# A change to a kernel

A Trainium2 kernel in Tile. Each change is traced through the code before it is run; then its result is given, and at the end why.

## The inputs

From the reference program:

~~~python
D_MODEL = 1024
BATCH = 1
SEQ = 256
DEPTH = 2
HEAD_DIM = 64
RET_HEADS = 4
FOX_HEADS = 4
RWKV_HEADS = 4
RET_W = RET_HEADS * HEAD_DIM
FOX_W = FOX_HEADS * HEAD_DIM
RWKV_W = RWKV_HEADS * HEAD_DIM
RET_CHUNK = 128
FOX_BLOCK = 128
ROPE_BASE = 10000.0
DECAY_LORA = 64
AAA_LORA = 64
GATE_LORA = 128
N_BRANCH = 3
D_FF = -(-(8 * D_MODEL) // (3 * 256)) * 256
NORM_EPS = 1e-6
RET_GN_EPS = 1e-5
RWKV_GN_EPS = 64e-5
RET_COLS = 4 * RET_W
FOX_COLS = 3 * FOX_W + FOX_HEADS
RWKV_COLS = 3 * RWKV_W + DECAY_LORA + AAA_LORA + GATE_LORA
GATE_COLS = N_BRANCH * D_MODEL
IN_COLS = RET_COLS + FOX_COLS + RWKV_COLS + GATE_COLS
kernel_name = "hybrid_retention_fox_rwkv7_gated_block"
_drawn_inputs = setup_inputs
def setup_inputs(seed: int = 0) -> dict:
    key = jax.random.key(seed)
    ks = jax.random.split(key, 32)
    f32 = jnp.float32
    nrm = lambda k, shape, s: (jax.random.normal(k, shape, f32) * s)
    L, D = DEPTH, D_MODEL
    return {
        "x": nrm(ks[0], (BATCH, SEQ, D), 1.0),
        "mix_norm": 1.0 + nrm(ks[1], (L, D), 0.02),
        "w_in": nrm(ks[2], (L, D, IN_COLS), D ** -0.5),
        "ret_gn": 1.0 + nrm(ks[3], (L, RET_W), 0.02),
        "fox_q_norm": 1.0 + nrm(ks[4], (L, HEAD_DIM), 0.02),
        "fox_k_norm": 1.0 + nrm(ks[5], (L, HEAD_DIM), 0.02),
        "fox_f_bias": 2.0 + nrm(ks[6], (L, FOX_HEADS), 0.5),
        "rwkv_mu": jax.random.uniform(ks[7], (L, RWKV_COLS), f32),
        "rwkv_w0": nrm(ks[8], (L, RWKV_W), 0.5),
        "rwkv_w2": nrm(ks[9], (L, DECAY_LORA, RWKV_W), 0.1),
        "rwkv_a0": nrm(ks[10], (L, RWKV_W), 0.1),
        "rwkv_a2": nrm(ks[11], (L, AAA_LORA, RWKV_W), 0.1),
        "rwkv_g2": nrm(ks[12], (L, GATE_LORA, RWKV_W), GATE_LORA ** -0.5),
        "rwkv_k_k": 0.85 + nrm(ks[13], (L, RWKV_W), 0.02),
        "rwkv_k_a": 1.0 + nrm(ks[14], (L, RWKV_W), 0.02),
        "rwkv_r_k": nrm(ks[15], (L, RWKV_W), 0.1),
        "rwkv_gn": 1.0 + nrm(ks[16], (L, RWKV_W), 0.02),
        "p_ret": nrm(ks[17], (L, RET_W, D), RET_W ** -0.5),
        "p_fox": nrm(ks[18], (L, FOX_W, D), FOX_W ** -0.5),
        "p_rwkv": nrm(ks[19], (L, RWKV_W, D), RWKV_W ** -0.5),
        "w_out": nrm(ks[20], (L, D, D), D ** -0.5),
        "ffn_norm": 1.0 + nrm(ks[21], (L, D), 0.02),
        "w_gate_up": nrm(ks[22], (L, D, 2 * D_FF), D ** -0.5),
        "w_down": nrm(ks[23], (L, D_FF, D), D_FF ** -0.5),
    }
def setup_inputs(seed=0):
    import zlib
    import numpy as np
    out = dict(_drawn_inputs(seed))
    spreads = {}
    factors = {'ret_gn': 6.434,
     'fox_q_norm': 8.0,
     'fox_k_norm': 8.0,
     'rwkv_k_k': 64.0,
     'rwkv_k_a': 5.611,
     'rwkv_gn': 6.255,
     'ffn_norm': 4.565}
    for name, (base, spread) in spreads.items():
        noise = np.random.default_rng([zlib.crc32(name.encode()), seed]).standard_normal(out[name].shape)
        drawn = base * np.exp(spread * noise) if base else spread * noise
        out[name] = __import__('jax').numpy.asarray(drawn.astype(out[name].dtype))
    for name, factor in factors.items():
        out[name] = (out[name] * factor).astype(out[name].dtype)
    return out
~~~

## The kernel

This version passes the check below. Parts that the changes do not touch are left out, as marked.

~~~python
from contextlib import ExitStack
import numpy as np
import concourse.bass as bass
import concourse.tile as tile
from concourse import mybir
F32 = mybir.dt.float32
F32R = mybir.dt.float32r
AF = mybir.ActivationFunctionType
ALU = mybir.AluOpType
AX = mybir.AxisListType
P = 128
T = 256
DM = 1024
KT = DM // P
DEPTH = 2
HD = 64
DFF = 2816
FT = DFF // P
C = 64
NC = T // C
B = 32
# ... lines 22 to 27 stand in the diff
    d = {}
    d["ident"] = np.eye(P, dtype=f)
    d["bones"] = (p[:, None] // HD == p[None, :] // HD).astype(f)
    d["sel"] = (p[:, None] // HD == np.arange(2)[None, :]).astype(f)
    t = np.arange(T)
    d["tri"] = np.stack([(p[:, None] + P * s) <= t[None, :] for s in range(2)], 1).astype(f)
    half = HD // 2
    inv = (10000.0 ** (-np.arange(half, dtype=f) / half)).astype(f)
    ang = (t.astype(f)[None, :] * inv[p % half][:, None]).astype(f)
    d["cos"] = np.cos(ang).astype(f)
    d["sin"] = (np.sin(ang) * np.where(p % HD < half, -1.0, 1.0)[:, None]).astype(f)
    lg = np.log1p(-np.exp2(-5.0 - np.arange(4, dtype=np.float64)))
    dist = t[None, None, :] - p[:, None, None]
    m = np.where(dist >= 0, np.exp(lg[None, :, None] * np.maximum(dist, 0)), 0.0) * HD ** -0.5
    d["retmask"] = m.astype(f)
    causal = np.where(p[None, :] <= p[:, None], 0.0, NEG)
    d["foxmask"] = np.concatenate([np.zeros((P, P)), causal], 1).astype(f)
    d["tinit"] = ((p[:, None, None] // 64) * 8 + np.arange(8)[None, :, None] == np.arange(Q)[None, None, :]).astype(f)
    d["smask"] = np.broadcast_to((np.arange(2 * T) % C != 0).astype(f), (P, 2 * T))
    s = p % C
    tt = np.arange(C)
    d["gmask"] = np.concatenate([s[:, None] <= tt[None, :], s[:, None] < tt[None, :]], 1).astype(f)
    d["nmask"] = ((s[:, None] // Q % 2 == 0) & (tt[None, :] // Q == s[:, None] // Q + 1)).astype(f)
    cols = [1e-6, 1e-6 * 0.5, 1e-5 * 0.5, 64e-5 * 0.5, 1.0, 10 * np.log(2.0), 0.0]
    d["cc"] = np.broadcast_to(np.array(cols, f)[None, :], (P, len(cols)))
    return {k: np.ascontiguousarray(v.reshape(P, -1), dtype=f) for k, v in d.items()}
CONSTS = _consts()
# ... lines 55 to 75 left out
def pack_inputs(inp, depth=DEPTH):
# ... lines 77 to 83 left out
    for l in range(depth):
        fb = np.broadcast_to(f["fox_f_bias"][l][None, :], (P, 4))
# ... lines 86 to 127 left out
class Kernel:
    def __init__(self, ctx, tc, d, depth=DEPTH, debug=None):
# ... lines 130 to 134 left out
        self.raw = e(tc.tile_pool(name="raw", bufs=2))
        self.spl = e(tc.tile_pool(name="spl", bufs=4))
        self.xp = e(tc.tile_pool(name="xp", bufs=4))
        self.ps = e(tc.tile_pool(name="ps", bufs=4, space=bass.MemoryType.PSUM))
# ... lines 139 to 142 left out
        pz = self.ps.tile([P, T], F32, tag="fr", bufs=1, name="pz")
# ... lines 144 to 149 left out
        w0 = self.raw.tile([P, 2080], F32, tag="raw", name=self.nm("raw"))
# ... lines 151 to 178 left out
    def nm(self, s):
        self.uid += 1
        return f"{s}_{self.uid}"
    def blocks(self, src, n, width=P, per=8):
        raw = self.raw.tile([P, 2080], F32, tag="raw", name=self.nm("raw"))
# ... lines 184 to 188 left out
    def piece(self, raw, s, m, width=P):
        nc = self.nc
        r = raw[:, s * width:(s + m) * width]
        hi = self.spl.tile([P, 1040], F32R, tag="whi", name=self.nm("whi"))
# ... lines 193 to 202 left out
    def gemm_pair(self, src, xs, w=None, tag="mm"):
        ps = self.ps.tile([P, 2, T], F32, tag=tag, bufs=4 if tag == "mm" else 2, name=self.nm("mm"))
# ... lines 205 to 213 left out
    def rsqrt(self, pool, tag, ss, scale, eps_half, shape, bufs=None):
# ... lines 215 to 218 left out
        nc.vector.tensor_scalar(out=z, in0=ss, scalar1=0.5 * scale, scalar2=eps_half, op0=ALU.mult, op1=ALU.add)
# ... lines 220 to 223 left out
        nc.vector.scalar_tensor_tensor(out=y, in0=u, scalar=1.5, in1=y, op0=ALU.add, op1=ALU.mult)
# ... lines 225 to 237 left out
    def norm(self, l, gname, raw=None):
# ... lines 239 to 254 left out
    def rstd(self, acc, natural):
        nc = self.nc
        for j in range(4):
# ... lines 258 to 260 left out
            else:
                sq = self.xp.tile([P, 2, T], F32, tag="sq", bufs=1, name=self.nm("sq"))
                nc.scalar.activation(sq, x, AF.Square)
                nc.vector.tensor_tensor(out=acc, in0=acc, in1=sq, op=ALU.add)
        tot = self.xp.tile([P, T], F32, tag="tot", bufs=1, name=self.nm("tot"))
        nc.vector.tensor_tensor(out=tot, in0=acc[:, 0, :], in1=acc[:, 1, :], op=ALU.add)
        pss = self.ps.tile([P, T], F32, tag="fr", bufs=1, name=self.nm("pss"))
# ... lines 268 to 274 left out
            rn = self.rsqrt(self.xp, "rn", pn, 1.0 / DM, 0.5e-6, [P, 2])
        return rstd, rn
    def mm3n(self, out, x, w, s, first, last):
        nc = self.nc
        (wh, wl), (xh, xl) = w, x
        nc.tensor.matmul(out, xh[:, s], wh, start=first, stop=False)
        nc.tensor.matmul(out, xh[:, s], wl, start=False, stop=False)
        nc.tensor.matmul(out, xl[:, s], wh, start=False, stop=last)
    def win(self, l, j, xs):
        return self.gemm_pair(self.d["win"][l, j], xs)
    def gemm_v(self, src, width, xs):
        ps = [self.ps.tile([P, width], F32, tag="mm", name=self.nm("mv")) for _ in range(2)]
        w = self.blocks(src, KT, width=width, per=4)
        for k in range(KT):
            for t in range(2):
                self.mm3n(ps[t], xs[k], w[k], slice(t * P, (t + 1) * P), k == 0, k == KT - 1)
        return ps
    def b2(self, ap):
        return ap.unsqueeze(1).broadcast_to([P, 2, T])
    def layer(self, l):
        tc, nc, d = self.tc, self.nc, self.d
        xs, acc, w = self.norm(l, "mixg", None if l else self.w0)
        with ExitStack() as st:
            e = st.enter_context
            self.big = e(tc.tile_pool(name="big", bufs=1))
            self.t2 = e(tc.tile_pool(name="t2", bufs=13))
            self.sm = e(tc.tile_pool(name="sm", bufs=1))
# ... lines 302 to 308 stand in the diff
                        nc.tensor.transpose(ps[:, i, t * P:(t + 1) * P], self.merged[0, j // 2, t][:, o:o + P], self.c["ident"])
                hi, lo = self.split(self.t2, ps, [P, 2, T], ("t2", "t2"), scale=0.5)
                mx += [(hi[:, i, :], lo[:, i, :]) for i in range(2)]
            for j in range(4):
                ps = self.gemm_pair(d["wo"][l, j], mx)
                x = self.xp.tile([P, 2, T], F32, tag="x", bufs=5, name=self.nm("x"))
                nc.vector.tensor_tensor(out=x, in0=self.xt[j], in1=ps, op=ALU.add)
                self.xt[j] = x
        self.ffn(l)
    def mixers(self, l, xs, acc, w):
        self.y = [None] * 3
        self.merged = []
        self.need = None
        ps = self.gemm_pair(self.d["win"][l, 0], xs, w, tag="rw")
        rstd, rn = self.rstd(acc, True)
        rw = self.rwkv_in(l, xs, rstd, ps)
        clock = {"gemm": 0.0, "rwkv": 0.0}
        run = {"gemm": self.gemms(l, xs, rstd, rn), "rwkv": self.rwkv(l, rw)}
        self.start = []
        def step(n):
            try:
                clock[n] += next(run[n])
            except StopIteration:
                del run[n], clock[n]
            for m, g in self.start:
                run[m], clock[m] = g, clock["gemm"]
            self.start = []
        while run:
            n = min(clock, key=clock.get)
            if n == "gemm" and self.need is not None and self.need in run:
                n = self.need
            step(n)
    def gemms(self, l, xs, rstd, rn):
        nc, d = self.nc, self.d
# ... lines 343 to 355 stand in the diff
        for b in (0, 1, 2):
            for c in range(2):
                ps = [self.ps.tile([P, 512], F32, tag="mm", name=self.nm("mg")) for _ in range(2)]
                for k0 in (0, 4):
                    w = self.blocks(d["wgate"][l, b, c, :, k0 * 512:(k0 + 4) * 512], 4, width=512, per=2)
# ... lines 361 to 367 stand in the diff
                    gates[b, c, t] = g
            if b == 0:
# ... lines 370 to 376 stand in the diff
                for c in range(2):
                    for t in range(2):
                        ps = self.ps.tile([P, 512], F32, tag="mm", name=self.nm("pp"))
                        for k in range(2):
                            self.mm3n(ps, (y[0][:, k, :], y[1][:, k, :]), w[2 * c + k], slice(t * P, (t + 1) * P), k == 0, k == 1)
                        g = gates[bb, c, t]
# ... lines 383 to 390 stand in the diff
        xs, acc, _ = self.norm(l, "ffng")
        hs = []
        with ExitStack() as st:
            e = st.enter_context
            hp = e(tc.tile_pool(name="hp", bufs=1))
            ft = e(tc.tile_pool(name="ft", bufs=3))
            for j in range(FT // 2):
                pg = self.gemm_pair(d["wg"][l, j, 0], xs)
                if j == 0:
                    rstd, _ = self.rstd(acc, False)
                pu = self.gemm_pair(d["wg"][l, j, 1], xs)
                t = ft.tile([P, 2, T], F32, tag="t", name=self.nm("t"))
                nc.vector.tensor_tensor(out=t, in0=pg, in1=self.b2(rstd), op=ALU.mult)
                nc.scalar.activation(t, t, AF.Silu)
                h = ft.tile([P, 2, T], F32, tag="h", name=self.nm("h"))
                nc.vector.tensor_tensor(out=h, in0=t, in1=pu, op=ALU.mult)
                hi, lo = self.split(hp, h, [P, 2, T], (f"hh{j}", f"hl{j}"))
                hs += [(hi[:, i, :], lo[:, i, :]) for i in range(2)]
            for j in range(4):
                ps = self.gemm_pair(d["wd"][l, j], hs)
                t = ft.tile([P, 2, T], F32, tag="t", name=self.nm("t"))
                nc.vector.tensor_tensor(out=t, in0=ps, in1=self.b2(rstd), op=ALU.mult)
                x = self.xp.tile([P, 2, T], F32, tag="x", bufs=5, name=self.nm("x"))
                nc.gpsimd.tensor_tensor(out=x, in0=self.xt[j], in1=t, op=ALU.add)
                self.xt[j] = x
    def t512(self, name, dt=F32):
        return self.t2.tile([P, 2, T], dt, tag="t2", name=self.nm(name))
    def rwkv_in(self, l, xs, rstd, ps):
        nc = self.nc
        rav = self.big.tile([P, 2 * NC, 3 * C], F32, tag="q6", bufs=1, name=self.nm("rav"))
# ... lines 421 to 425 left out
        def mix(j, pj, dd):
            for i in range(2):
                nc.vector.scalar_tensor_tensor(out=dst[j][:, i, :], in0=dd[:, i, :], scalar=self.prm(l, "mu", 2 * j + i),
                                               in1=pj[:, i, 1:], op0=ALU.mult, op1=ALU.add)
        last = None
        for j in range(4):
            if j:
                ps = self.gemm_pair(self.d["win"][l, j], xs, tag="rw" if j == 1 else "mm")
            pj = self.big.tile([P, 2, T + 1], F32, tag="pj", bufs=2, name=self.nm("pj"))
            nc.gpsimd.memset(pj[:, :, 0:1], 0.0)
            nc.vector.tensor_tensor(out=pj[:, :, 1:], in0=ps, in1=self.b2(rstd), op=ALU.mult)
            dd = self.t512("dd")
            nc.gpsimd.tensor_tensor(out=dd, in0=pj[:, :, 0:T], in1=pj[:, :, 1:], op=ALU.subtract)
            if last:
                mix(*last)
            last = j, pj, dd
        mix(*last)
        return r, k, v, wg, rav
    @staticmethod
    def ch(ap):
        return ap.rearrange("p a (c t) -> p (a c) t", t=C)
    def rwkv(self, l, rw):
        nc, c = self.nc, self.c
        r, k, v, wg, rav = rw
        big, sm = self.big, self.sm
        pt = lambda n: self.ps.tile([P, 2, T], F32, tag="rw", bufs=2, name=self.nm(n))
        ch = self.ch
        fl = lambda t: t.rearrange("p a t -> p (a t)")
        xw = sm.tile([P, T], F32, name="xw")
        nc.scalar.activation(xw[:64, :], wg[0:64, 0, :], AF.Tanh)
        sg = sm.tile([P, T], F32, name="sg")
        nc.scalar.activation(sg, wg[:, 1, :], AF.Tanh, scale=0.5)
        nc.vector.tensor_scalar(out=sg, in0=sg, scalar1=0.5, scalar2=0.5, op0=ALU.mult, op1=ALU.add)
# ... lines 459 to 464 stand in the diff
            nc.tensor.matmul(pa[:, i, :], w2a2[64:128, i * P:(i + 1) * P], wg[64:128, 0, :], start=True, stop=True)
        hb = sm.tile([P, 12], F32, name="hb")
        nc.gpsimd.tensor_scalar(out=hb[:, 0:4], in0=self.prm(l, "w0", 0, 4), scalar1=0.5, scalar2=None, op0=ALU.mult)
        nc.gpsimd.tensor_scalar(out=hb[:, 4:6], in0=self.prm(l, "ka", 0, 2), scalar1=0.5, scalar2=None, op0=ALU.mult)
        nc.gpsimd.tensor_scalar(out=hb[:, 6:8], in0=self.prm(l, "ka", 0, 2), scalar1=-0.5, scalar2=1.0, op0=ALU.mult, op1=ALU.add)
        tw, ta = self.t512("tw"), self.t512("ta")
        for i in range(2):
            nc.scalar.activation(tw[:, i, :], pw[:, i, :], AF.Tanh, scale=0.5, bias=hb[:, i:i + 1])
            nc.scalar.activation(ta[:, i, :], pa[:, i, :], AF.Tanh, scale=0.5, bias=hb[:, 2 + i:3 + i])
        pg = pt("pg")
        for i in range(2):
# ... lines 476 to 482 stand in the diff
        nc.sync.dma_start(smask, self.dc("smask"))
        nc.vector.tensor_tensor_scan(out=fl(sc), data0=fl(smask), data1=fl(tw), initial=0.0, op0=ALU.mult, op1=ALU.add)
        pp = big.tile([P, 2 * NC, C + 1], F32, name="pdec")
        nc.gpsimd.memset(pp[:, :, 0:1], 1.0)
# ... lines 487 to 497 stand in the diff
        nc.vector.tensor_scalar(out=m, in0=pss, scalar1=1e-24, scalar2=None, op0=ALU.max)
        nc.scalar.activation(y, m, AF.Ln, scale=float(2.0 ** 20))
        nc.scalar.activation(y, y, AF.Exp, scale=-0.5, bias=self.cc(5))
        nc.scalar.activation(u, y, AF.Square)
# ... lines 502 to 509 stand in the diff
        nc.vector.scalar_tensor_tensor(out=bk[:, :, 0:C], in0=ch(ka), scalar=0.5, in1=ch(pinv), op0=ALU.mult, op1=ALU.mult)
        k2 = self.t512("k2")
        for i in range(2):
            nc.scalar.activation(k2[:, i, :], ta[:, i, :], AF.Identity, scale=hb[:, 4 + i:5 + i], bias=hb[:, 6 + i:7 + i])
        nc.vector.tensor_tensor(out=k2, in0=k2, in1=k, op=ALU.mult)
        nc.vector.tensor_tensor(out=bk[:, :, C:2 * C], in0=ch(k2), in1=ch(pinv), op=ALU.mult)
        nc.vector.tensor_tensor(out=rav[:, :, 0:C], in0=ch(r), in1=pp[:, :, 1:], op=ALU.mult)
        nc.gpsimd.tensor_copy(rav[:, :, 2 * C:], ch(v))
        rs = self.t2.tile([P, 2, NC, C], F32, tag="t2", name=self.nm("rs"))
        r4 = rav.rearrange("p (a c) x -> p a c x", a=2)
# ... lines 520 to 534 stand in the diff
        gg = big.tile([P, NU, 3 * C], F32, name="gg")
        for a in range(2):
            pg2 = [self.ps.tile([P, NC, 2 * C], F32, tag="rw", bufs=2, name=self.nm("pgm")) for _ in range(2)]
            for q in range(NC):
                for h in range(2):
                    nc.tensor.matmul(pg2[h][:, q, :], bk[hs[h], a * NC + q, :], rav[hs[h], a * NC + q, 0:2 * C],
                                     start=True, stop=True)
# ... lines 542 to 548 stand in the diff
            o = b * Q
            nc.sync.dma_start(d1[b].rearrange("u s t -> s u t"), gg[o:o + Q, :, 2 * C + o:2 * C + o + Q])
        lt = big.tile([P, Q, Q], F32, name="lt")
        for g4 in range(2):
            nc.sync.dma_start(lt[g4 * 64:(g4 + 1) * 64].rearrange("p s t -> p (s t)"), d1.rearrange("b u s t -> (b u) (s t)"))
# ... lines 554 to 566 stand in the diff
                ptr = self.ps.tile([P, 2 * NC, 64], F32, tag="rw", bufs=2, name=self.nm("ptr"))
                for q in range(NC):
                    src = bk[:, a * NC + q, :] if which else rav[:, a * NC + q, C:]
                    nc.tensor.transpose(ptr[:, 2 * q:2 * q + 2, :].rearrange("p h d -> p (h d)"), src, idn)
                if which:
                    nc.scalar.copy(gg[:, us, 0:C], ptr)
                else:
                    nc.scalar.copy(ma[0:64, us, C:], ptr[0:64])
                    mean = sm.tile([P, 2 * NC], F32, tag="mean", bufs=2, name=self.nm("mean"))
# ... lines 576 to 589 stand in the diff
            nc.vector.tensor_tensor(out=tmp[:, :, 0:n], in0=ti[:, :, 0:n],
# ... lines 591 to 618 stand in the diff
        px = self.ps.tile([P, NU, B], F32, tag="rw", bufs=2, name=self.nm("px1"))
        for u in range(NU):
            nc.tensor.matmul(px[B:C, u, :], gg[0:B, u, 2 * C + B:], t1[0:B, u, :], start=True, stop=True, tile_position=(0, B))
        nc.scalar.copy(v1[B:C], px[B:C])
        px = self.ps.tile([P, NU, B], F32, tag="rw", bufs=2, name=self.nm("px2"))
# ... lines 624 to 637 stand in the diff
                for h in range(2):
                    u = unit(a, q, h)
                    nc.tensor.matmul(pa[hs[h], q - 1, :], uw[0:64, u, C:], gg[0:64, u, 0:2 * C], start=True, stop=True,
                                     tile_position=(0, h * 64))
# ... lines 642 to 648 stand in the diff
                pS = self.ps.tile([P, 64], F32, tag="rw", bufs=2, name=self.nm("pS"))
                for h in range(2):
                    u = unit(a, q, h)
                    nc.tensor.matmul(pS[hs[h], :], gg[:, u, 0:C], uw[:, u, 0:C], start=True, stop=q == 0,
                                     tile_position=(0, h * 64))
                    if q:
                        nc.tensor.matmul(pS[hs[h], :], ar[hs[h], a, q, 0:C], S[a][q - 1][hs[h], :], start=False, stop=True)
                ns = sm.tile([P, 64], F32, tag="S", bufs=2 * NC - 2, name=self.nm("S"))
                if q == 0:
                    nc.vector.tensor_copy(ns, pS)
                else:
# ... lines 660 to 666 stand in the diff
                for h in range(2):
                    u = unit(a, q, h)
                    nc.tensor.matmul(py[hs[h], a, q, :], uw[:, u, 0:C], gg[:, u, C:2 * C], start=True, stop=q == 0,
# ... lines 670 to 679 stand in the diff
        yn = self.t512("yn")
        for a in range(2):
            nc.vector.scalar_tensor_tensor(out=yn[:, a, :], in0=py[:, a].rearrange("p c t -> p (c t)"),
                                           scalar=self.prm(l, "rgn", a), in1=rsd[:, a, :], op0=ALU.mult, op1=ALU.mult)
        nc.vector.tensor_tensor(out=yn, in0=yn, in1=bon, op=ALU.add)
        nc.vector.tensor_tensor(out=yn, in0=yn, in1=g, op=ALU.mult)
        self.dbg("rwkv", l, yn)
        self.y[2] = self.split(self.t2, yn, [P, 2, T], ("t2", "t2"))
    def fox_in(self, l, xs, rstd, rn, got):
        nc = self.nc
        q, k = self.t512("fq"), self.t512("fk")
        for j, t in ((4, q), (5, k)):
            ps = self.win(l, j, xs)
            nc.vector.tensor_tensor(out=t, in0=ps, in1=self.b2(rstd), op=ALU.mult)
            yield
        pv = self.gemm_v(self.d["wv"][l, :, 0:KT * 260], 260, xs)
        v = self.t512("fv")
        z = self.sm.tile([P, 2, 4], F32, name="fz")
        for t in range(2):
            nc.scalar.activation(v[:, t, :], pv[t][:, 0:256], AF.Copy, scale=rn[:, t:t + 1])
            nc.vector.scalar_tensor_tensor(out=z[:, t, :], in0=pv[t][:, 256:260], scalar=rn[:, t:t + 1],
                                           in1=self.prm(l, "fb", 0, 4), op0=ALU.mult, op1=ALU.add)
        got += [q, k, v, z]
        yield
    def fox(self, l, fx):
        nc, c = self.nc, self.c
        q, k, v, z = fx
        big, sm = self.big, self.sm
        fl = lambda t: t.rearrange("p a t -> p (a t)")
        pt = lambda n, shape: self.ps.tile(shape, F32, tag="fr", bufs=1, name=self.nm(n))
        na, lf = sm.tile([P, 2, 4], F32, name="na"), sm.tile([P, 2, 4], F32, name="lf")
        nc.vector.scalar_tensor_tensor(out=na, in0=z, scalar=-1.0, in1=z, op0=ALU.mult, op1=ALU.min)
# ... lines 712 to 717 stand in the diff
        crow = sm.tile([4, T], F32, name="crow")
# ... lines 719 to 725 stand in the diff
        nc.tensor.matmul(pq[:, 1, :], c["tri"][:, 0, P:T], lf[:, 0, :], start=True, stop=False)
# ... lines 727 to 735 stand in the diff
        gqk = sm.tile([P, 1], F32, name="gqk")
        nc.vector.tensor_tensor(out=gqk, in0=self.prm(l, "fq"), in1=self.prm(l, "fk"), op=ALU.mult)
        nc.vector.scalar_tensor_tensor(out=k, in0=k, scalar=gqk, in1=rk, op0=ALU.mult, op1=ALU.mult)
        sq2 = self.t512("fsq2")
        nc.scalar.activation(sq2, q, AF.Square)
        pn = pt("pn", [P, 2, 2, 2])
        for t in range(2):
            for a in range(2):
# ... lines 744 to 755 stand in the diff
                nc.tensor.matmul(pl[:, 0:n], q[s, a, t * P:(t + 1) * P], k[s, a, 0:n], start=True, stop=True)
                bias = self.sm.tile([P, T], F32, tag="fbias", bufs=2, name=self.nm("fbias"))
                nc.vector.scalar_tensor_tensor(out=bias[:, 0:n], in0=ck[:, h, 0:n], scalar=cq[:, t, h:h + 1],
                                               in1=c["foxmask"][:, T - n:T], op0=ALU.subtract, op1=ALU.add)
                nc.vector.scalar_tensor_tensor(out=lg[:, h, 0:n], in0=pl[:, 0:n], scalar=rq[:, t, a, h % 2:h % 2 + 1],
                                               in1=bias[:, 0:n], op0=ALU.mult, op1=ALU.subtract)
            nmx = sm.tile([P, 4], F32, tag="nmx", bufs=2, name=self.nm("nmx"))
            nc.vector.tensor_reduce(out=nmx, in_=lg[:, :, 0:n], axis=AX.X, op=ALU.max, negate=True)
            sums = sm.tile([P, 4], F32, tag="sums", bufs=2, name=self.nm("sums"))
            for h in range(4):
                nc.scalar.activation(lg[:, h, 0:n], lg[:, h, 0:n], AF.Exp, bias=nmx[:, h:h + 1], accum_out=sums[:, h:h + 1])
            rc = sm.tile([P, 4], F32, tag="rc", bufs=2, name=self.nm("rc"))
            nc.vector.reciprocal(rc, sums)
            for h in range(4):
                nc.vector.tensor_scalar(out=lg[:, h, 0:n], in0=lg[:, h, 0:n], scalar1=rc[:, h:h + 1], scalar2=None, op0=ALU.mult)
            for b in range(t + 1):
                px = self.ps.tile([P, 4, P], F32, tag="fr", bufs=1, name=self.nm("px"))
                for h in range(4):
                    nc.tensor.transpose(px[:, h, :], lg[:, h, b * P:(b + 1) * P], c["ident"])
                if b == 0:
# ... lines 776 to 782 stand in the diff
            vs = slice(h * 64, h * 64 + 64)
            nc.tensor.matmul(py[s, a, 0:P], v[:, 0, vs], pT0[:, h, 0:P], start=True, stop=True)
            nc.tensor.matmul(py[s, a, P:T], v[:, 0, vs], pT0[:, h, P:T], start=True, stop=False)
            nc.tensor.matmul(py[s, a, P:T], v[:, 1, vs], pT1[:, h, :], start=False, stop=True)
        self.dbg("fox", l, py)
# ... lines 788 to 794 stand in the diff
            yield
        g = self.t512("rg")
        ps = self.win(l, 8, xs)
        nc.vector.tensor_tensor(out=g, in0=ps, in1=self.b2(rstd), op=ALU.mult)
        yield
        pv = self.gemm_v(self.d["wv"][l, :, KT * 260:], 256, xs)
        v = self.t2.tile([P, 2, 4, 64], F32, tag="t2", name=self.nm("rv"))
        for t in range(2):
            nc.scalar.activation(v[:, t].rearrange("p h d -> p (h d)"), pv[t], AF.Copy, scale=rn[:, t:t + 1])
        got += [qk, g, v]
        yield
    def ret(self, l, rt):
        nc, c = self.nc, self.c
        qk, g, v = rt
# ... lines 809 to 815 stand in the diff
        cs = self.t512("cs")
        nc.sync.dma_start(cs[:, 0, :], self.dc("cos"))
        nc.sync.dma_start(cs[:, 1, :], self.dc("sin"))
# ... lines 819 to 825 stand in the diff
            nc.vector.scalar_tensor_tensor(out=v[:, t], in0=vm[:, t].unsqueeze(2).broadcast_to([P, 4, 64]),
                                           scalar=-1.0 / HD, in1=v[:, t], op0=ALU.mult, op1=ALU.add)
        sg = self.t512("rsg")
        nc.scalar.activation(sg, g, AF.Tanh, scale=0.5)
# ... lines 830 to 838 stand in the diff
            ps = self.ps.tile([P, 384], F32, tag="fr", bufs=1, name=self.nm("psc"))
            nc.tensor.matmul(ps[:, 0:T], qk[s, 2 + a, 0:P], qk[s, a, :], start=True, stop=True)
# ... lines 841 to 857 stand in the diff
        for a in range(2):
            nc.vector.scalar_tensor_tensor(out=y[:, a, :], in0=y[:, a, :], scalar=gh[:, a:a + 1], in1=rs[:, a, :], op0=ALU.mult, op1=ALU.mult)
        nc.vector.tensor_tensor(out=y, in0=y, in1=g, op=ALU.mult)
        self.dbg("ret", l, y)
        self.y[0] = self.split(self.t2, y, [P, 2, T], ("t2", "t2"))
    def dbg(self, name, l, t):
        ap = self.debug.get((name, l))
        if ap is not None:
            o = self.t512("dbg")
            self.nc.vector.tensor_copy(o, t)
            self.nc.sync.dma_start(ap, o)
    def finish(self):
        for j in range(4):
            self.nc.sync.dma_start(self.d["out"][:, 2 * j:2 * j + 2, :], self.xt[j])
def build(tc, d, depth=DEPTH, debug=None):
    with ExitStack() as ctx:
        k = Kernel(ctx, tc, d, depth, debug)
        for l in range(depth):
            k.layer(l)
        k.finish()
def kernel(**inputs):
    import concourse.bacc as bacc
    from concourse.bass_utils import run_bass_kernel_spmd
    nc = bacc.Bacc("TRN2", target_bir_lowering=False, num_devices=1)
    packed = pack_inputs(inputs)
    arrays, d = {}, {}
# ... lines 884 to 892 left out
~~~

## The check

Each version is built for the chip and then run in the instruction-level simulator with its race detector on. The run must end, and the outputs must be finite and agree with the reference within bounds. A version can fail by a data race, a semaphore race, a deadlock, NaN or inf, wrong values, a read of memory that it has not written, or a refusal by the build. The simulator fills memory that was never written with NaN and refuses most reads of bytes that still belong to an earlier tile. Tile gives a tile its slot at its first write; tiles of one tag take their slots in the order in which the code first writes them, while other ready work may be reordered; a deadlock over slots is found when the kernel is built. The race detector takes semaphore waits and drains, with what follows from them, as order. Queue order serves between TensorE's matmuls and transposes, except in the row-tile case below; on another engine it does not order a compute instruction's write after an earlier compute instruction's read, whatever the distance. It also counts as data races, when nothing orders them, two engines on one PSUM bank and 32-partition quadrant, reads included; two matmuls from different row tiles of one tiling mode into one bank and quadrant; and two Pool instructions in which different Q7 cores both read or both write the same 16 partitions, the cores being counted from each operand's start partition. A wait on an engine's compute instruction covers its earlier compute instructions. Most reads of SBUF or PSUM bytes last written under another tensor's name are refused, padding included.

## Change 1, to the kernel above

~~~diff
--- before.py
+++ after.py
@@ -22,6 +22,7 @@
 Q = 16
 NEG = 1e30
 HALF_EXP = -0.5 * float(np.exp(-0.5))
+PACE = {'gemms0': 6.0, 'gemms1': 6.0, 'gemms2': 0.0, 'gemms3': 6.0, 'gemms4': 0.0, 'gemms5': 6.5, 'rwkv0': 4.0, 'rwkv1': 4.0, 'rwkv2': 4.0, 'rwkv3': 2.0, 'rwkv4': 8.0, 'rwkv5': 6.0, 'rwkv6': 1.0, 'rwkv7': 3.0, 'rwkv8': 6.0, 'rwkv9': 3.0, 'rwkv10': 3.0, 'rwkv11': 2.0, 'rwkv12': 6.0, 'rwkv13': 4.0, 'rwkv14': 4.0, 'rwkv15': 4.0, 'rwkv16': 3.0, 'rwkv17': 1.5, 'rwkv18': 2.0, 'rwkv19': 1.0, 'fox0': 4.0, 'fox1': 4.0, 'fox2': 1.0, 'fox3': 8.0, 'fox4': 10.0, 'ret0': 6.0, 'ret1': 3.0, 'ret2': 4.0, 'ret3': 1.0}
 def _consts():
     p = np.arange(P)
     f = np.float32
@@ -302,7 +303,7 @@
             self.mixers(l, xs, acc, w)
             mx = []
             for j in range(4):
-                ps = self.ps.tile([P, 2, T], F32, tag="mm", name=self.nm("pt"))
+                ps = self.ps.tile([P, 2, T], F32, tag="rw", bufs=2, name=self.nm("pt"))
                 for i in range(2):
                     o = (2 * j + i) % 4 * P
                     for t in range(2):
@@ -343,13 +344,13 @@
         fx = []
         self.need = None
         for _ in self.fox_in(l, xs, rstd, rn, fx):
-            yield 6.0
+            yield PACE["gemms0"]
         self.start.append(("fox", self.fox(l, fx)))
         rt = []
         for _ in self.ret_in(l, xs, rstd, rn, rt):
-            yield 6.0
+            yield PACE["gemms1"]
         self.start.append(("ret", self.ret(l, rt)))
-        yield 0.0
+        yield PACE["gemms2"]
         sc = self.sm.tile([P, 2], F32, name="gsc")
         nc.vector.tensor_scalar(out=sc, in0=rn, scalar1=0.5, scalar2=None, op0=ALU.mult)
         gates = {}
@@ -361,7 +362,7 @@
                     for k in range(4):
                         for t in range(2):
                             self.mm3n(ps[t], xs[k0 + k], w[k], slice(t * P, (t + 1) * P), k0 + k == 0, k0 + k == KT - 1)
-                    yield 6.0
+                    yield PACE["gemms3"]
                 for t in range(2):
                     g = self.big.tile([P, 512], F32, tag="gate", bufs=8, name=self.nm("gate"))
                     nc.scalar.activation(g, ps[t], AF.Tanh, scale=sc[:, t:t + 1])
@@ -370,7 +371,7 @@
                 continue
             for bb in ((0, 1) if b == 1 else (2,)):
                 self.need = ("ret", "fox", "rwkv")[bb]
-                yield 0.0
+                yield PACE["gemms4"]
                 self.need = None
                 y = self.y[bb]
                 w = self.blocks(d["pp"][l, bb], 4, width=512, per=2)
@@ -383,8 +384,8 @@
                         nc.vector.scalar_tensor_tensor(out=g, in0=g, scalar=1.0, in1=ps, op0=ALU.add, op1=ALU.mult)
                         if bb:
                             m = gates[0, c, t]
-                            nc.gpsimd.tensor_tensor(out=m, in0=m, in1=g, op=ALU.add)
-                yield 6.5
+                            (nc.vector if bb == 2 else nc.gpsimd).tensor_tensor(out=m, in0=m, in1=g, op=ALU.add)
+                yield PACE["gemms5"]
         self.merged = gates
     def ffn(self, l):
         tc, nc, d = self.tc, self.nc, self.d
@@ -459,6 +460,7 @@
         lora = self.t512("lora")
         nc.sync.dma_start(fl(lora), self.d["par"][l, :, P_RES:])
         w2a2, g2 = lora[:, 0, :], lora[:, 1, :]
+        yield PACE["rwkv0"]
         pw, pa = pt("pw"), pt("pa")
         for i in range(2):
             nc.tensor.matmul(pw[:, i, :], w2a2[0:64, i * P:(i + 1) * P], xw[0:64, :], start=True, stop=True)
@@ -476,7 +478,7 @@
             nc.tensor.matmul(pg[:, i, :], g2[:, i * P:(i + 1) * P], sg, start=True, stop=True)
         g = self.t512("g")
         nc.scalar.copy(g, pg)
-        yield 4.0
+        yield PACE["rwkv1"]
         nc.vector.tensor_scalar(out=tw, in0=tw, scalar1=1.0, scalar2=None, op0=ALU.add)
         sc = self.t512("sc")
         smask = self.t512("smask")
@@ -487,11 +489,12 @@
         nc.scalar.activation(pp[:, :, 1:], ch(sc), AF.Exp, scale=HALF_EXP)
         pinv = self.t512("pinv")
         nc.scalar.activation(pinv, sc, AF.Exp, scale=-HALF_EXP)
-        yield 4.0
+        yield PACE["rwkv2"]
         kkr, sq = self.t512("kkr"), self.t512("kksq")
         for i in range(2):
             nc.scalar.activation(kkr[:, i, :], k[:, i, :], AF.Identity, scale=self.prm(l, "kk", i))
         nc.scalar.activation(sq, kkr, AF.Square)
+        yield PACE["rwkv3"]
         pss = pt("pss")
         nc.tensor.matmul(fl(pss), c["bones"], fl(sq), start=True, stop=True)
         m, y, u = self.t512("m"), self.t512("y"), self.t512("u")
@@ -502,8 +505,8 @@
         nc.vector.scalar_tensor_tensor(out=u, in0=u, scalar=-0.5, in1=m, op0=ALU.mult, op1=ALU.mult)
         nc.vector.scalar_tensor_tensor(out=y, in0=u, scalar=1.5, in1=y, op0=ALU.add, op1=ALU.mult)
         nc.vector.tensor_tensor(out=kkr, in0=kkr, in1=y, op=ALU.mult)
-        yield 8.0
-        bk = big.tile([P, 2 * NC, 2 * C], F32, tag="q4", bufs=6, name=self.nm("bk"))
+        yield PACE["rwkv4"]
+        bk = big.tile([P, 2 * NC, 2 * C], F32, tag="q4", bufs=7, name=self.nm("bk"))
         nc.vector.scalar_tensor_tensor(out=rav[:, :, C:2 * C], in0=ch(kkr), scalar=-1.0, in1=pp[:, :, 0:C], op0=ALU.mult, op1=ALU.mult)
         ka = self.t512("ka")
         nc.vector.scalar_tensor_tensor(out=ka, in0=ta, scalar=1.0, in1=kkr, op0=ALU.add, op1=ALU.mult)
@@ -520,15 +523,16 @@
         p4 = pp.rearrange("p (a c) x -> p a c x", a=2)
         pend = p4[:, :, 0:NC - 1, C:C + 1].broadcast_to([P, 2, NC - 1, C])
         nc.gpsimd.tensor_tensor(out=rs[:, :, 1:, :], in0=r4[:, :, 1:, 0:C], in1=pend, op=ALU.mult)
-        yield 6.0
+        yield PACE["rwkv5"]
         rkk = self.t512("rkk")
         for i in range(2):
             nc.vector.scalar_tensor_tensor(out=rkk[:, i, :], in0=r[:, i, :], scalar=self.prm(l, "rk", i), in1=k2[:, i, :], op0=ALU.mult, op1=ALU.mult)
+        yield PACE["rwkv6"]
         pb = pt("pb")
         nc.tensor.matmul(fl(pb), c["bones"], fl(rkk), start=True, stop=True)
         bon = self.t512("bon")
         nc.vector.tensor_tensor(out=bon, in0=v, in1=pb, op=ALU.mult)
-        yield 3.0
+        yield PACE["rwkv7"]
         NU = 4 * NC
         unit = lambda a, q, h: (a * NC + q) * 2 + h
         hs = (slice(0, 64), slice(64, P))
@@ -542,7 +546,7 @@
             for h in range(2):
                 nc.vector.tensor_tensor(out=gg[:, unit(a, 0, h):unit(a + 1, 0, 0):2, C:], in0=pg2[h],
                                         in1=c["gmask"].unsqueeze(1).broadcast_to([P, NC, 2 * C]), op=ALU.mult)
-        yield 6.0
+        yield PACE["rwkv8"]
         d1 = self.dr.tile([4, NU, Q, Q], F32, name=f"d1_{l}")
         d2 = self.dr.tile([4, NU, Q, Q], F32, name=f"d2_{l}")
         for b in range(4):
@@ -554,13 +558,13 @@
         nc.gpsimd.memset(lt.rearrange("p s t -> p (s t)")[:, 0:Q * Q:Q + 1], 1.0)
         ti = big.tile([P, 8, Q], F32, name="ti")
         nc.sync.dma_start(ti, self.dc("tinit"))
-        tt = big.tile([P, NU, C], F32, tag="q4", bufs=6, name=self.nm("tt"))
+        tt = big.tile([P, NU, C], F32, tag="q4", bufs=7, name=self.nm("tt"))
         nc.gpsimd.memset(tt[0:C], 0.0)
-        nn = big.tile([P, NU, C], F32, name="nn")
-        nc.gpsimd.tensor_tensor(out=nn[0:C], in0=gg[0:C, :, 2 * C:], in1=c["nmask"][0:C].unsqueeze(1).broadcast_to([C, NU, C]), op=ALU.mult)
         idn = c["ident"]
         ma = big.tile([P, NU, 2 * C], F32, tag="q8", bufs=2, name=self.nm("ma"))
         uw = big.tile([P, NU, 2 * C], F32, tag="q8", bufs=2, name=self.nm("uw"))
+        nn, dn = ma[C:P, :, 0:C], ma[C:P, :, C:]
+        nc.gpsimd.tensor_tensor(out=nn, in0=gg[0:C, :, 2 * C:], in1=c["nmask"][0:C].unsqueeze(1).broadcast_to([C, NU, C]), op=ALU.mult)
         for which in range(2):
             for a in range(2):
                 us = slice(a * 2 * NC, (a + 1) * 2 * NC)
@@ -576,14 +580,14 @@
                     nc.vector.tensor_reduce(out=mean[64:P], in_=ptr[64:P], axis=AX.X, op=ALU.add)
                     nc.vector.scalar_tensor_tensor(out=uw[64:P, us, 0:C], in0=mean[64:P].unsqueeze(2).broadcast_to([64, 2 * NC, 64]),
                                                    scalar=-1.0 / HD, in1=ptr[64:P], op0=ALU.mult, op1=ALU.add)
-            yield 3.0
+            yield PACE["rwkv9"]
         for u0 in range(0, NU, 8):
             pm = self.ps.tile([P, 8, 64], F32, tag="rw", bufs=2, name=self.nm("pm"))
             for u in range(8):
                 nc.tensor.matmul(pm[0:64, u, :], gg[64:P, u0 + u, 2 * C:], uw[64:P, u0 + u, 0:C], start=True, stop=True,
                                  tile_position=(64, 0))
             nc.scalar.copy(ma[0:64, u0:u0 + 8, 0:C], pm[0:64])
-        yield 3.0
+        yield PACE["rwkv10"]
         tmp = big.tile([P, 8, Q], F32, name="ttmp")
         for i in range(1, Q):
             n = i + 1
@@ -591,28 +595,27 @@
                                     in1=lt[:, 0:n, i].unsqueeze(1).broadcast_to([P, 8, n]), op=ALU.mult)
             nc.vector.tensor_reduce(out=ti[:, :, i], in_=tmp[:, :, 0:n], axis=AX.X, op=ALU.add)
             if i % 6 == 0:
-                yield 2.0
+                yield PACE["rwkv11"]
         for g4 in range(2):
             nc.sync.dma_start(d2.rearrange("b u c j -> (b u) c j")[:, g4 * 8:(g4 + 1) * 8, :].rearrange("q c j -> q (c j)"),
                               ti[g4 * 64:(g4 + 1) * 64].rearrange("p c j -> p (c j)"))
         for b in range(4):
             o = b * Q
             nc.sync.dma_start(tt[o:o + Q, :, o:o + Q], d2[b].rearrange("u c j -> c u j"))
-        yield 6.0
+        yield PACE["rwkv12"]
         for u0 in range(0, NU, 8):
             us = slice(u0, u0 + 8)
-            dn = self.t2.tile([P, 8, C], F32, tag="t2", name=self.nm("dn"))
-            nc.vector.transpose(dn[0:C], tt[0:C, us])
+            nc.vector.transpose(dn[:, us], tt[0:C, us])
             px = self.ps.tile([P, 8, C], F32, tag="rw", bufs=2, name=self.nm("pn1"))
             for u in range(8):
-                nc.tensor.matmul(px[0:C, u, :], nn[0:C, u0 + u, :], dn[0:C, u, :], start=True, stop=True)
+                nc.tensor.matmul(px[0:C, u, :], nn[:, u0 + u, :], dn[:, u0 + u, :], start=True, stop=True, tile_position=(C, 0))
             vn = self.t2.tile([P, 8, C], F32, tag="t2", name=self.nm("vn"))
             nc.scalar.copy(vn[0:C], px[0:C])
             px = self.ps.tile([P, 8, C], F32, tag="rw", bufs=2, name=self.nm("pn2"))
             for u in range(8):
                 nc.tensor.matmul(px[0:C, u, :], vn[0:C, u, :], tt[0:C, u0 + u, :], start=True, stop=True)
             nc.vector.tensor_tensor(out=tt[0:C, us], in0=tt[0:C, us], in1=px[0:C], op=ALU.add)
-        yield 4.0
+        yield PACE["rwkv13"]
         t1 = self.t2.tile([P, NU, B], F32, tag="t2", name=self.nm("t1"))
         nc.vector.transpose(t1[0:B], tt[0:B, :, 0:B])
         v1 = self.t2.tile([P, NU, B], F32, tag="t2", name=self.nm("v1"))
@@ -624,14 +627,14 @@
         for u in range(NU):
             nc.tensor.matmul(px[0:B, u, :], v1[B:C, u, :], tt[B:C, u, B:], start=True, stop=True, tile_position=(B, 0))
         nc.scalar.copy(tt[0:B, :, B:], px[0:B])
-        yield 4.0
+        yield PACE["rwkv14"]
         for u0 in range(0, NU, 4):
             pu = self.ps.tile([P, 4, 2 * C], F32, tag="rw", bufs=2, name=self.nm("pu"))
             for u in range(4):
                 nc.tensor.matmul(pu[0:64, u, :], tt[0:64, u0 + u, :], ma[0:64, u0 + u, :], start=True, stop=True)
             nc.scalar.copy(uw[0:64, u0:u0 + 4, :], pu[0:64])
-        yield 4.0
-        ar = big.tile([P, 2, NC, 2 * C], F32, tag="q4", bufs=6, name=self.nm("ar"))
+        yield PACE["rwkv15"]
+        ar = big.tile([P, 2, NC, 2 * C], F32, tag="q4", bufs=7, name=self.nm("ar"))
         for a in range(2):
             pa = self.ps.tile([P, NC - 1, 2 * C], F32, tag="rw", bufs=2, name=self.nm("par"))
             for q in range(1, NC):
@@ -642,7 +645,7 @@
             nc.vector.tensor_tensor(out=ar[:, a, 1:, :], in0=pa, op=ALU.mult,
                                     in1=p4[:, a, 0:NC - 1, C:C + 1].broadcast_to([P, NC - 1, 2 * C]))
         nc.vector.tensor_tensor(out=ar[:, :, 1:, C:], in0=ar[:, :, 1:, C:], in1=rs[:, :, 1:, :], op=ALU.add)
-        yield 3.0
+        yield PACE["rwkv16"]
         S = [[None] * NC for _ in range(2)]
         for q in range(NC - 1):
             for a in range(2):
@@ -660,7 +663,7 @@
                     nc.vector.scalar_tensor_tensor(out=ns, in0=S[a][q - 1], scalar=pp[:, a * NC + q - 1, C:C + 1], in1=pS,
                                                    op0=ALU.mult, op1=ALU.add)
                 S[a][q] = ns
-            yield 1.5
+            yield PACE["rwkv17"]
         py = self.ps.tile([P, 2, NC, C], F32, tag="ry", bufs=1, name=self.nm("py"))
         for q in range(NC):
             for a in range(2):
@@ -670,10 +673,11 @@
                                      tile_position=(0, h * 64))
                     if q:
                         nc.tensor.matmul(py[hs[h], a, q, :], S[a][q - 1][hs[h], :], ar[hs[h], a, q, C:], start=False, stop=True)
-        yield 2.0
+        yield PACE["rwkv18"]
         pyf = py.rearrange("p a c t -> p (a c t)")
         ysq = self.t512("ysq")
         nc.scalar.activation(fl(ysq), pyf, AF.Square)
+        yield PACE["rwkv19"]
         pv = pt("pv")
         nc.tensor.matmul(fl(pv), c["bones"], fl(ysq), start=True, stop=True)
         rsd = self.rsqrt(self.t2, "t2", pv, 1.0 / HD, 0.5 * 64e-5, [P, 2, T])
@@ -712,6 +716,7 @@
         nc.scalar.activation(na, na, AF.Exp)
         nc.scalar.activation(na, na, AF.Ln, bias=self.cc(4))
         nc.vector.scalar_tensor_tensor(out=lf, in0=z, scalar=0.0, in1=na, op0=ALU.min, op1=ALU.subtract)
+        yield PACE["fox0"]
         pc = pt("pc", [P, T])
         for t in range(2):
             nc.tensor.matmul(pc[0:4, :], lf[:, t, :], c["tri"][:, t, :], start=t == 0, stop=t == 1)
@@ -719,7 +724,7 @@
         nc.scalar.copy(crow, pc[0:4, :])
         dc = self.dr.tile([4, T], F32, name=f"dc_{l}")
         nc.sync.dma_start(dc, crow)
-        ck = big.tile([P, 4, T], F32, tag="q4", bufs=6, name=self.nm("ck"))
+        ck = big.tile([P, 4, T], F32, tag="q4", bufs=7, name=self.nm("ck"))
         nc.sync.dma_start(ck.rearrange("p h t -> p (h t)"), dc.rearrange("h t -> (h t)").partition_broadcast(P))
         pq = pt("pcq", [P, 2, 4])
         nc.tensor.matmul(pq[:, 0, :], c["tri"][:, 0, 0:P], lf[:, 0, :], start=True, stop=True)
@@ -727,9 +732,10 @@
         nc.tensor.matmul(pq[:, 1, :], c["tri"][:, 1, P:T], lf[:, 1, :], start=False, stop=True)
         cq = sm.tile([P, 2, 4], F32, name="cq")
         nc.vector.tensor_copy(cq, pq)
-        yield 4.0
+        yield PACE["fox1"]
         sq = self.t512("fsq")
         nc.scalar.activation(sq, k, AF.Square)
+        yield PACE["fox2"]
         pk = pt("pk", [P, 2, T])
         nc.tensor.matmul(fl(pk), c["bones"], fl(sq), start=True, stop=True)
         rk = self.rsqrt(self.t2, "t2", pk, 1.0 / HD, 0.5e-6, [P, 2, T])
@@ -744,12 +750,12 @@
                 nc.tensor.matmul(pn[:, t, a, :], sq2[:, a, t * P:(t + 1) * P], c["sel"], start=True, stop=True)
         rq = self.rsqrt(sm, "rq", pn, 1.0 / HD, 0.5e-6, [P, 2, 2, 2], 3)
         nc.vector.tensor_scalar(out=rq, in0=rq, scalar1=HD ** -0.5, scalar2=None, op0=ALU.mult)
-        yield 8.0
-        pT0 = big.tile([P, 4, T], F32, tag="q4", bufs=6, name=self.nm("pT0"))
+        yield PACE["fox3"]
+        pT0 = big.tile([P, 4, T], F32, tag="q4", bufs=7, name=self.nm("pT0"))
         pT1 = self.t2.tile([P, 4, P], F32, tag="t2", name=self.nm("pT1"))
         for t in range(2):
             n = P * (t + 1)
-            lg = big.tile([P, 4, T], F32, tag="q4", bufs=6, name=self.nm("lg"))
+            lg = big.tile([P, 4, T], F32, tag="q4", bufs=7, name=self.nm("lg"))
             for h in range(4):
                 a, s = h // 2, slice((h % 2) * 64, (h % 2) * 64 + 64)
                 pl = self.ps.tile([P, T], F32, tag="fr", bufs=1, name=self.nm("pl"))
@@ -776,7 +782,7 @@
                     nc.scalar.copy(pT0[:, :, t * P:(t + 1) * P], px)
                 else:
                     nc.scalar.copy(pT1, px)
-            yield 10.0
+            yield PACE["fox4"]
         py = self.ps.tile([P, 2, T], F32, tag="fr", bufs=1, name=self.nm("pyf"))
         for h in range(4):
             a, s = h // 2, slice((h % 2) * 64, (h % 2) * 64 + 64)
@@ -788,7 +794,7 @@
         self.y[1] = self.split(self.t2, py, [P, 2, T], ("t2", "t2"))
     def ret_in(self, l, xs, rstd, rn, got):
         nc = self.nc
-        qk = self.big.tile([P, 4, T], F32, tag="q4", bufs=6, name=self.nm("rqk"))
+        qk = self.big.tile([P, 4, T], F32, tag="q4", bufs=7, name=self.nm("rqk"))
         for j in (6, 7):
             ps = self.win(l, j, xs)
             nc.vector.tensor_tensor(out=qk[:, 2 * (j - 6):2 * (j - 6) + 2, :], in0=ps, in1=self.b2(rstd), op=ALU.mult)
@@ -809,7 +815,7 @@
         big, sm = self.big, self.sm
         fl = lambda t: t.rearrange("p a t -> p (a t)")
         b4 = lambda ap: ap.unsqueeze(1).broadcast_to([P, 4, T])
-        sw = big.tile([P, 4, T], F32, tag="q4", bufs=6, name=self.nm("rsw"))
+        sw = big.tile([P, 4, T], F32, tag="q4", bufs=7, name=self.nm("rsw"))
         for i in range(4):
             o = (i ^ 1) * 32
             nc.sync.dma_start(sw[i * 32:i * 32 + 32], qk[o:o + 32])
@@ -819,7 +825,7 @@
         nc.gpsimd.tensor_tensor(out=qk, in0=qk, in1=b4(cs[:, 0, :]), op=ALU.mult)
         nc.vector.tensor_tensor(out=sw, in0=sw, in1=b4(cs[:, 1, :]), op=ALU.mult)
         nc.vector.tensor_tensor(out=qk, in0=qk, in1=sw, op=ALU.add)
-        yield 6.0
+        yield PACE["ret0"]
         vm = sm.tile([P, 2, 4], F32, name="vm")
         nc.vector.tensor_reduce(out=vm, in_=v, axis=AX.X, op=ALU.add)
         for t in range(2):
@@ -830,9 +836,9 @@
         nc.vector.scalar_tensor_tensor(out=g, in0=sg, scalar=1.0, in1=g, op0=ALU.add, op1=ALU.mult)
         gh = sm.tile([P, 2], F32, name="rgh")
         nc.gpsimd.tensor_scalar(out=gh, in0=self.prm(l, "retgn", 0, 2), scalar1=0.5, scalar2=None, op0=ALU.mult)
-        sc = big.tile([P, 4, T], F32, tag="q4", bufs=6, name=self.nm("rsc"))
+        sc = big.tile([P, 4, T], F32, tag="q4", bufs=7, name=self.nm("rsc"))
         sc1 = self.t2.tile([P, 4, P], F32, tag="t2", name=self.nm("rsc1"))
-        rmask = big.tile([P, 4, T], F32, tag="q4", bufs=6, name=self.nm("rmask"))
+        rmask = big.tile([P, 4, T], F32, tag="q4", bufs=7, name=self.nm("rmask"))
         nc.sync.dma_start(rmask, self.dc("retmask"))
         for h in range(4):
             a, s = h // 2, slice((h % 2) * 64, (h % 2) * 64 + 64)
@@ -841,17 +847,18 @@
             nc.tensor.matmul(ps[:, T:], qk[s, 2 + a, P:T], qk[s, a, P:T], start=True, stop=True)
             nc.vector.tensor_tensor(out=sc[:, h, :], in0=ps[:, 0:T], in1=rmask[:, h, :], op=ALU.mult)
             nc.vector.tensor_tensor(out=sc1[:, h, :], in0=ps[:, T:], in1=rmask[:, h, 0:P], op=ALU.mult)
-            yield 3.0
+            yield PACE["ret1"]
         py = self.ps.tile([P, 2, T], F32, tag="fr", bufs=1, name=self.nm("pyr"))
         for h in range(4):
             a, s = h // 2, slice((h % 2) * 64, (h % 2) * 64 + 64)
             nc.tensor.matmul(py[s, a, 0:P], v[:, 0, h, :], sc[:, h, 0:P], start=True, stop=True)
             nc.tensor.matmul(py[s, a, P:T], v[:, 0, h, :], sc[:, h, P:T], start=True, stop=False)
             nc.tensor.matmul(py[s, a, P:T], v[:, 1, h, :], sc1[:, h, :], start=False, stop=True)
-        yield 4.0
+        yield PACE["ret2"]
         y, sq = self.t512("ry"), self.t512("rsq")
         nc.scalar.activation(sq, py, AF.Square)
         nc.scalar.copy(y, py)
+        yield PACE["ret3"]
         pv = self.ps.tile([P, 2, T], F32, tag="fr", bufs=1, name=self.nm("pvr"))
         nc.tensor.matmul(fl(pv), c["bones"], fl(sq), start=True, stop=True)
         rs = self.rsqrt(self.t2, "t2", pv, 1.0 / HD, 0.5e-5, [P, 2, T])
~~~

### Trace

1. Hunks in order.
 - PACE replaces literal yields and adds new ones: rwkv0, rwkv3, rwkv6, rwkv19, fox0, fox2, ret3. These decide how the four generators interleave.
 - The `pt` transposes after the mixers move from tag mm to rw (2 banks).
 - The bb == 2 gate add moves from Pool to VectorE.
 - Tag q4 goes from bufs 6 to 7, in `big`.
 - `nn` becomes `ma[C:P, :, 0:C]` and `dn` becomes `ma[C:P, :, C:]`. The `nn` and t2 `dn` tiles go, and the pn1 matmul gains `tile_position=(C, 0)`.

2. Space. A q4 slot is 4*256*4 = 4096 B (`bk`: 8*128*4 = 4096 B). The removed `nn` was 16*64*4 = 4096 B. Net growth in `big` is 0. PSUM: mm 4 + rw 2 + fr 1 + ry 1 = 8 banks, as before.

3. Are the `ma` upper-half bytes free? The printed writers of `ma` are `ma[0:64, us, C:]` and `ma[0:64, u0:u0 + 8, 0:C]`, and the reader is `ma[0:64, u0 + u, :]`. All sit on partitions 0-63. `nn` is written by Pool on 64-127, columns 0:64, and `dn` by VectorE on columns 64:128, each before the pn1 matmul reads it, under the tile's own name. ma still takes its q8 slot before uw. Disjoint and written, so this closes.

4. Operands. The Pool op has both inputs at partition 0 and its output at 64, all in SBUF. Cores 0-3 by the count from operand start write 64-127, and no other Pool instruction printed writes those `ma` bytes. The DVE transpose works in 32x32 blocks; both partition ranges are whole blocks and each u has 64 columns, so blocks do not straddle a gap. `tt` holds only diagonal 16-blocks at that point, so the blockwise transpose still suffices.

5. Row tiles. pn1 now runs from row tile 64 into `px[0:C]`, and pn2 from row tile 0 into another rw tile. With u0=0, pn1 takes one slot and pn2 the other. At u0=8, pn1 reuses a slot after `nc.scalar.copy(vn[0:C], px[0:C])`, which itself waited for the first matmuls. pn2's slot is released by the VectorE add. The pn1 and pn2 matmuls never share a bank without a cross-engine wait between them.

6. The bb == 2 add on VectorE reads `m`, last written by Pool at bb == 1. Both are tracked tile accesses, so a semaphore is generated. The `pt` tiles in rw come after all rwkv work, and each is released by its split.

7. Do the new yields reorder anything that holds a single slot? Tag fr has one buffer, used by both fox and ret. `ret` holds fr across a yield: `pyr` is written, then `yield PACE["ret2"]`, and only then are `sq` and `y` read from it. The other fr tiles of fox and ret are consumed before their next yield on the printed lines. So the clocks must be run.

8. Early clocks (ties go in the order gemm, rwkv, fox, ret).
 - gemm: 6, 12, 18 from `fox_in`. The next step starts fox and does j=6, giving 24, so fox starts at 24.
 - gemm then goes 30, 36, 42 and `yield 0` leaves 42, so ret starts at 42. Gate steps follow: 48, 54, 60, 66.
 - rwkv: 4, 8, 12, 14, 22, 28, 29, 32, 38, 41, 44, 47, 49, 51, 57, 61, 65. It uses rw and t2, never fr.

9. fox, new: 24, then fox0 28, fox1 32, fox2 33, fox3 41, fox4 51 after t=0, and fox4 61 after t=1. Its last segment, which allocates `pyf` and splits it, runs when 61 is the minimum.
 ret: 42, ret0 48, ret1 four times 51, 54, 57, 60, then the segment run at 60 writes `pyr` and leaves ret at 64.

10. Around 60: gemm runs at 60 and becomes 66. ret runs at 60, writes `pyr`, and becomes 64. rwkv runs at 61 and becomes 65. Now the minimum is fox at 61, against ret 64, rwkv 65, gemm 66. `self.need` is None, since gemm has not reached its first `need` in b == 1. So fox's last segment is emitted between the write of `pyr` and its reads.

11. Is this new? Before the change, fox was 24, 28, 36, 46, 56, so its last segment ran at 56, before ret's 60. The extra 4.0 of fox0 and 1.0 of fox2 moved it to 61, inside the window 60 to 64.

12. Would this just wait, with ret's reads hoisted by the scheduler? The emitted order is:
 - `pyr` matmuls (fr);
 - `py = self.ps.tile([P, 2, T], F32, tag="fr", bufs=1, name=self.nm("pyf"))` and its matmuls;
 - `self.y[1] = self.split(self.t2, py, ..., ("t2", "t2"))`, first writes of two t2 tiles;
 - later `y, sq = self.t512("ry"), self.t512("rsq")`, with `nc.scalar.activation(sq, py, AF.Square)` and `nc.scalar.copy(y, py)`, first writes of two more t2 tiles.
 `pyf` needs the only fr slot, which is freed once `pyr` has been read. Those reads are the first writes of `rsq` and `ry`. In tag t2 these come after the first writes of fox's split tiles, which need the values of `pyf`. The cycle is: pyf -> release of pyr -> rsq/ry -> t2 turn behind the fox hi/lo -> pyf. More free t2 slots do not open it, as the order within the tag is fixed. The body of `split` is left out, but its tiles hold data derived from `py`, so their content cannot precede `pyf`.

13. Can rwkv's t2 tiles help? They use neither `pyr` nor `pyf`, so nothing there releases fr. The remaining yields (rwkv0, 3, 6, 19, ret3) stand where no rw or fr tile is held.

14. Weighing: the `ma` overlay, the row tile change and the space sum close. The fox/ret interleave closes a slot cycle over fr and t2 that does not depend on timing, only on emitted order, in layer 0 already. The expected failure is a deadlock found at build.

Verdict before the run: it deadlocks (chance of passing: 7 in 100).

### Result

The version deadlocked.

~~~text
DeadlockException: Deadlock detected!
Tile pyf_238_1518 (needed by I-1519, InstMatmult from kernel.py::790) is waiting for a slot of tag 'fr' of pool 'ps' (bufs=1); all of that tag's slots are held by pyr_233_1466.
Tile whi_328_1932 (needed by I-1934, InstTensorCopy from kernel.py::195) is waiting for a slot of tag 'whi' of pool 'spl' (bufs=4); all of that tag's slots are held by whi_308_1842, whi_310_1846, whi_317_1884, whi_319_1888.
Tile raw_341_2004 (needed by I-2005, InstDMACopy from kernel.py::185) is waiting for a slot of tag 'raw' of pool 'raw' (bufs=2); all of that tag's slots are held by raw_327_1930, raw_332_1964.
If the tiles on a line above must be live at the same time, raise bufs= for their tag or give some of them another tag.
  line 895, in kernel: with tile.TileContext(nc) as tc:
~~~

## Trying a fix

Steps 9 to 12 found it: pyf_238_1518 waits for the `fr` slot that pyr_233_1466 holds across `yield PACE["ret2"]`; the whi and raw lines name later waits. The fix puts the reads before that yield. Separately, step 4 missed that `nn` on Pool puts cores 0-3 on partitions 64-127.

~~~diff
--- before.py
+++ after.py
@@ -565,5 +565,5 @@
         uw = big.tile([P, NU, 2 * C], F32, tag="q8", bufs=2, name=self.nm("uw"))
         nn, dn = ma[C:P, :, 0:C], ma[C:P, :, C:]
-        nc.gpsimd.tensor_tensor(out=nn, in0=gg[0:C, :, 2 * C:], in1=c["nmask"][0:C].unsqueeze(1).broadcast_to([C, NU, C]), op=ALU.mult)
+        nc.vector.tensor_tensor(out=nn, in0=gg[0:C, :, 2 * C:], in1=c["nmask"][0:C].unsqueeze(1).broadcast_to([C, NU, C]), op=ALU.mult)
         for which in range(2):
             for a in range(2):
@@ -855,9 +855,8 @@
             nc.tensor.matmul(py[s, a, P:T], v[:, 0, h, :], sc[:, h, P:T], start=True, stop=False)
             nc.tensor.matmul(py[s, a, P:T], v[:, 1, h, :], sc1[:, h, :], start=False, stop=True)
-        yield PACE["ret2"]
         y, sq = self.t512("ry"), self.t512("rsq")
         nc.scalar.activation(sq, py, AF.Square)
         nc.scalar.copy(y, py)
-        yield PACE["ret3"]
+        yield PACE["ret2"] + PACE["ret3"]
         pv = self.ps.tile([P, 2, T], F32, tag="fr", bufs=1, name=self.nm("pvr"))
         nc.tensor.matmul(fl(pv), c["bones"], fl(sq), start=True, stop=True)
~~~

With both reads of `pyr` in its own segment, no interleaving puts `pyf` between the write of `pyr` and them, and here `rsq` and `ry` take t2 slots ahead of fox's split. About ten of 13 t2 tiles are then live, the bodies left out being the doubt. The full-width `lt` memset puts cores 4-7 on partitions 64-127, perhaps with no wait against `nn`; VectorE removes that pairing. No space is added. A race hidden behind the build failure remains the main risk. Chance of passing: 80 in 100.

The patched version passed the check.

The run confirms that moving both reads before the yield cures the slot cycle; no chip ran it. It gives up the yield between the write of `pyr` and its reads, whose `PACE["ret2"]` is added to the yield after them, and Pool's share in `nn`. The VectorE hunk was not tested alone, so a need for it is unproven, as is "no wait against `nn`". Nor had step 4 "missed" the cores: it says "Cores 0-3". The t2 count was a guess at left-out lines.

## Why change 1 failed

Two rules of the check decide it: tiles of one tag are first written in code order, and a slot is free only after its tile's last read. A one-slot tile held across a yield therefore deadlocks when another generator takes that tag in the gap and the held tile's remaining reads cannot come before the new tile's use; otherwise the new tile only waits. The old kernel held it across the same yield; pacing alone protected it, with fox's last segment at 56, before `pyr` was written at 60.

On a chip. The build stops while the instructions are being ordered, so no program exists and nothing reaches a chip.

The trace in hindsight. Steps 8 to 10 decided it and hold, by running the clocks to fox 61, ret 64, rwkv 65 and gemm 66. The tile numbers confirm that order: between `pyr_233` and `pyf_238` lie four names, which match the `t1`, `v1`, `px1` and `px2` of the rwkv segment run at 61. Step 11's old sequence 24, 28, 36, 46, 56 also recounts. Step 12's `t2` link rests on the left-out body of `split`, and the message does not print it, so that part stays likely. The patched version settles the doubts of steps 3, 5 and 6 under this check, since it keeps the `ma` overlay, the row-tile move, the VectorE add and the `rw` transposes. Of step 4 it leaves the Pool write of `nn` open, since that write now runs on VectorE. That step asks only whether another Pool instruction writes those `ma` bytes, while the check's rule for Pool cores is about the same 16 partitions, whatever the bytes, so its argument does not close the point.

To carry over. When a change retimes or adds yields between interleaved generators, rerun the clocks and look for tiles held across a yield that fill all the slots of their tag while another generator takes that tag, then check whether their release waits on the new tile, through first writes that come later in another shared tag or through the data.
